# A change to a kernel

A Trainium2 kernel in raw Bass. Each change is traced through the code before it is run; then its result is given, and at the end why.

## The inputs

From the reference program:

~~~python
D_MODEL = 1024
BATCH = 1
SEQ = 256
DEPTH = 1
D_MIX = D_MODEL
ATTN_WIDTH = D_MIX // 2
CONV_WIDTH = D_MIX - ATTN_WIDTH
N_HEADS = 8
HEAD_DIM = ATTN_WIDTH // N_HEADS
CONV_KERNEL = 31
MOBA_BLOCK = 256
MOBA_TOPK = 3
Q_CHUNK = 64
ROPE_THETA = 10000.0
D_FF = -(-8 * D_MODEL // (3 * 256)) * 256
EPS = 1e-6
D_IN = 3 * ATTN_WIDTH + 2 * CONV_WIDTH
DEPTH_2 = 2
CHUNK = 64
Q_BLOCK = 128
N_MIXERS = 2
N_HEADS_2 = 16
HEAD_DIM_2 = 64
D_ATT = N_HEADS_2 * HEAD_DIM_2
SSM_GROUP = 16
D_SSM = D_MODEL
N_GROUPS = D_SSM // SSM_GROUP
STATE = 64
_FF_RAW = -(-8 * D_MODEL // 3)
D_FF_2 = -(-_FF_RAW // 256) * 256
N_FOX = (DEPTH_2 + 1) // 2
N_S5 = DEPTH_2 // 2
DT_MIN = 1e-3
DT_MAX = 1e-1
_drawn_inputs = setup_inputs
def setup_inputs(seed=0):
    out = dict(first_inputs(seed))
    for name, value in second_inputs(seed + 1).items():
        if name != "x":
            out[name + "_2"] = value
    return out
def setup_inputs(seed=0):
    import zlib
    import numpy as np
    out = dict(_drawn_inputs(seed))
    spreads = {}
    factors = {'norm1_g': 3.243,
     'glu_b': 3.31,
     'q_norm_g': 8.0,
     'k_norm_g': 8.0,
     'conv_ln_g': 3.288,
     'conv_ln_b': 3.356,
     'norm2_g': 2.704,
     'fox_q_gain_2': 4.9,
     'fox_k_gain_2': 4.862,
     's5_lam_re_2': 200.0,
     'mix_post_gain_2': 12.055,
     'ffn_pre_gain_2': 7.476,
     'ffn_post_gain_2': 42.208,
     's5_log_dt_2': 54.784,
     's5_lam_im_2': 50.032,
     's5_b_re_2': 64.0,
     's5_b_im_2': 64.0,
     's5_c_re_2': 64.0,
     's5_c_im_2': 64.0}
    for name, (base, spread) in spreads.items():
        noise = np.random.default_rng([zlib.crc32(name.encode()), seed]).standard_normal(out[name].shape)
        drawn = base * np.exp(spread * noise) if base else spread * noise
        out[name] = jnp.asarray(drawn.astype(out[name].dtype))
    for name, factor in factors.items():
        out[name] = (out[name] * factor).astype(out[name].dtype)
    return out
~~~

## The kernel

This version passes the check below. Parts that the changes do not touch are left out, as marked.

~~~python
import math
from contextlib import ExitStack
import numpy as np
import concourse.bass as bass
from concourse import mybir
F32 = mybir.dt.float32
F32R = mybir.dt.float32r
BF16 = mybir.dt.bfloat16
ACT = mybir.ActivationFunctionType
ALU = mybir.AluOpType
AX = mybir.AxisListType
P = 128
TOK = 256
RT = TOK // P
D = 1024
KT = D // P
# ... lines 17 to 24 left out
TAPS = 31
TAPG = 8
# ... lines 27 to 32 stand in the diff
SC = 16
T = 8
# ... lines 35 to 37 left out
UNIT = 2048
RAW = 4
RING = 2
NEG = -3.0e38
NORMS = ("n1", "q", "k", "ln", "f1", "fp", "blk0", "blk1", "blk2", "blk3", "pm0", "f2", "pf0", "s", "pm1", "f3", "pf1")
NORM_COUNTS = {st: 1 if st in ("q", "k", "ln") or st[:3] == "blk" else RT for st in NORMS}
class Program:
# ... lines 45 to 49 left out
    KINDS = {
        "nat_ready": (("n1", "ao", "fo"), 2),
        "diag": (("s",), 2), "spread": (("s",), 1), "spread_out": (("s",), 1),
        "transposed": (("n1", "ao", "f1", "fp", "fo", "f2", "s", "f3"), 8),
        "high_ready": (("n1", "ao", "f1", "fp", "fo", "f2", "s", "yg", "f3"), 8),
        "act_ready": (("n1", "ao", "f1", "fp", "fo", "f2", "s", "yg", "f3"), 8),
        "squares": (("n1", "f1", "fp", "pm0", "f2", "pf0", "s", "pm1", "f3", "pf1"),
                    {"n1": 2, "f1": 2, "fp": 2, "pm0": 4, "f2": 2, "pf0": 4, "s": 2, "pm1": 4, "f3": 2, "pf1": 4}),
        "scale": (("pf0", "pf1"), 1), "first_var": (("pm0", "pf0", "pm1", "pf1"), RT), "second": (("o1", "f1", "o2", "f2", "o3", "f3"), 1),
        "head_sums": (("q", "k", "ln", "blk0", "blk1", "blk2", "blk3"), 1),
        "var": (NORMS, NORM_COUNTS), "rstd": (NORMS, NORM_COUNTS),
        "first": (("o1", "f1", "o2", "f2", "o3", "f3"), 1),
        "x_ready": (("f1", "fp", "pm0", "pf0", "pm1", "pf1"), 2 * RT),
        "normed": (("pm0", "pf0", "pm1", "pf1"), 2 * RT),
        "sq": (("q", "k", "blk0", "blk1", "blk2", "blk3"), 2),
        "silu": (("f1", "f2", "f3"), RT * FP), "prod": (("f1", "f2", "f3"), FP), "gturned": (("f1", "f2", "f3"), FP),
        "ghigh": (("f1", "f2", "f3"), FP), "glow": (("f1", "f2", "f3"), FP),
# ... lines 67 to 71 left out
    def resolve(self, name):
# ... lines 73 to 77 left out
        if kind in ("transposed", "high_ready", "act_ready"):
            counts["ao"] = counts["fo"] = KT // 2
            for s in ("f1", "fp", "f2", "f3"):
# ... lines 81 to 87 left out
    def past(self, name, value):
        return self.sem(name), self.resolve(name)[1] + value
    def gate_up(self, wg, wu, h, cols):
        rows = slice(512 * h, 512 * h + 512)
        return [(slice(256 * i, 256 * i + 256), w[rows, cols].rearrange("(k p) c -> p k c", p=P))
                for i, w in enumerate((wg, wu))]
    def plan_units(self):
        io = self.io
        self.units = []
        self.first = {}
# ... lines 98 to 129 left out
        fox = io["fox_w_in_2"][0]
# ... lines 131 to 142 left out
    def place(self):
# ... lines 144 to 277 left out
        self.ps = ctx.enter_context(nc.psum_tensor("ps", [P, 8, 512], F32))
# ... lines 279 to 282 left out
        self.wrawlow = at("wrawlow", [P, RAW, UNIT], F32R, self.where["wraw"])
        early = {n: at(f"early_{n}", [P, UNIT], F32R, o) for n, o in (
            ("gain", self.where["postgain0"]), ("nat", self.where["nat"]), ("c", R0 + 36864), ("a", R0 + 49152),
# ... lines 286 to 289 left out
        self.early = {}
        for name, i, buf in (("f1.up", 0, "gain"), ("f1.up", 1, "nat"), ("fox", 0, "gain"), ("fox", 1, "nat"),
                             ("o2", 2, "c"), ("o2", 3, "d"), ("f2.up", 0, "a"), ("f2.up", 1, "b"),
# ... lines 293 to 298 stand in the diff
            self.free_at.append(last.get(place, 0) if place is not None else 0)
# ... lines 300 to 302 left out
        self.landed = [s(f"raw_landed{i}") for i in range(RAW)]
        self.hi_done, self.lo_done, self.used = s("hi_done"), s("lo_done"), s("unit_used")
# ... lines 305 to 315 stand in the diff
            sp.dma_start(dst[:, :, cols], view).then_inc(self.landed[n0 % RAW], 16)
    def load_table_half(self, sp, h):
        slots = self.wraw[:, 2 - 2 * h:4 - 2 * h, :].rearrange("p s (j w) -> p (s j) w", j=2)
        half = self.Td.rearrange("p (j h q) c -> h p j (q c)", j=4, h=2)[h]
        sp.dma_start(slots, half).then_inc(self.sem(f"table_in{h}"), 16)
# ... lines 321 to 323 left out
    def split_high(self, act, n0, it=0):
        act.wait_ge(self.landed[n0 % RAW], self.landed_at[n0] + 32 * it)
        if self.free_at[n0]:
            act.wait_ge(self.used, self.free_at[n0] + 4 * it)
        act.activation(self.high_of(n0), self.wraw[:, n0 % RAW, :], ACT.Copy).then_inc(self.hi_done, 1)
    def split_low(self, dve, n0, it=0):
        n = n0 + 4 * it
        dve.wait_ge(self.hi_done, n + 1)
        dve.tensor_tensor(self.low_of(n0), self.wraw[:, n0 % RAW, :],
                          self.high_of(n0).bitcast(F32), ALU.subtract).then_inc(self.lo_done, 1)
    def load_first(self, sp, view):
        for k in range(4):
            done = self.landed[0] if k == 3 else self.sem(f"first_landed{k}")
            sp.dma_start(self.wraw[:, 0, 512 * k:512 * k + 512], view[:, k, :]).then_inc(done, 16)
# ... lines 338 to 342 left out
    def low_piece(self, dve, n, i, count):
        cols = slice(i * UNIT // count, (i + 1) * UNIT // count)
        done = self.lo_done if i == count - 1 else self.sem(f"unit{n}_low")
# ... lines 346 to 351 left out
    def mm_features(self, pe, n0, bank, it=0, ready=None, order=range(KT), middle=None, late=None):
        pe.wait_ge(self.lo_done, n0 + 4 * it + 1)
        high, low = self.high_of(n0), self.low_of(n0)
        for f in range(2):
            out = self.ps[:, bank, f * TOK:(f + 1) * TOK]
            for i, k in enumerate(order):
                if late and f == 0 and i in late:
                    late[i]()
# ... lines 360 to 362 left out
                wh, wl = high[:, c:c + P], low[:, c:c + P]
# ... lines 364 to 368 left out
        last.then_inc(self.used, 1)
    def mm_quarter(self, pe, n0, banks, half, k, ready=None, low=None, rows=range(RT), it=0):
        if low is not None:
            pe.wait_ge(*low)
        elif k == 0:
            pe.wait_ge(self.lo_done, n0 + 4 * it + 1)
        ka = 4 * half + k
        if ready is not None:
            pe.wait_ge(*self.past(ready, ka + 1))
        wh, wl = (t[:, k * 512:(k + 1) * 512] for t in (self.high_of(n0), self.low_of(n0)))
        for r in rows:
            out = self.ps[:, banks[r], :]
            xh, xl = self.actH[:, ka, r * P:(r + 1) * P], self.actL[:, ka, r * P:(r + 1) * P]
            pe.matmul(out, xh, wh, start=(ka == 0), stop=False)
            pe.matmul(out, xh, wl, start=False, stop=False)
# ... lines 384 to 402 stand in the diff
    def mm_down(self, pe, n0, base, xh, xl, ka, kn, r, k, cols):
# ... lines 404 to 406 left out
        for x, w, st, sp_ in ((h, hi, ka == 0, False), (h, lo, False, False), (l, hi, False, ka == kn - 1)):
            for c in cols:
                last = pe.matmul(self.ps[:, base + 2 * r + c, :], x, w[c], start=st, stop=sp_)
        return last
    def mm_k_pair(self, pe, n0, base, xh, xl, k0, kn, waits=(), step=1, middle=None, row_one=None):
        pe.wait_ge(self.lo_done, n0 + 1)
        order = [(k, r) for k in range(2) for r in range(RT)] if row_one is None else \
            [(k, r) for r in range(RT) for k in range(2)]
        for k, r in order:
# ... lines 416 to 420 left out
            last = self.mm_down(pe, n0, base, xh, xl, k0 + k, kn, r, k, range(2))
            if middle and (k, r) == (0, RT - 1):
                middle()
        last.then_inc(self.used, 1)
    def mm_last_rows(self, pe, units, base, xh, xl, kn, ready, name, half=None, end=None):
        k0 = {n: kn - 2 * len(units) + 2 * i for i, n in enumerate(units)}
        for n in units:
            pe.wait_ge(self.lo_done, n + 1)
            for k in range(2):
                pe.wait_ge(*ready(k0[n] + k))
                last = self.mm_down(pe, n, base, xh, xl, k0[n] + k, kn, 0, k, range(2))
        last.then_inc(self.sem(name + "_first"), 1)
        for n in units[:-1]:
            for k in range(2):
                last = self.mm_down(pe, n, base, xh, xl, k0[n] + k, kn, 1, k, range(2))
            last.then_inc(self.used, 1)
        n = units[-1]
        for c in range(2):
            for k in range(2):
                last = self.mm_down(pe, n, base, xh, xl, k0[n] + k, kn, 1, k, (c,))
# ... lines 441 to 444 left out
        last.then_inc(self.used, 1)
# ... lines 446 to 450 left out
    def keep_warm(self, pe, bank, count=WARM):
# ... lines 452 to 454 left out
    def pe_turn_scaled(self, pe, st, banks):
# ... lines 456 to 460 left out
        def late(kt):
            pe.wait_ge(*self.past(st + "_act_ready", kt - len(banks) + 1))
# ... lines 463 to 468 left out
        return late
    def pe_turn(self, pe, st, banks, n=KT):
        for r in range(RT):
            pe.wait_ge(*self.past(st + "_nat_ready", r + 1))
        for kt in range(n):
            if kt >= len(banks):
                pe.wait_ge(*self.past(st + "_act_ready", kt - len(banks) + 1))
# ... lines 476 to 479 left out
    def row_spot(self, banks, r, kt):
        c = 2 * r * P + kt % 4 // 2 * P
# ... lines 482 to 487 stand in the diff
    def act_row_turn(self, act, st, banks, r, kts, gain):
        for kt in kts:
            act.wait_ge(*self.past(st + "_transposed", KT * r + kt // 4 * 4 + 4))
            if kt % 4 >= 2:
                act.wait_ge(*self.past(st + "_act_ready", KT * r + kt - 1))
            act.activation(self.actH[:, kt, r * P:(r + 1) * P], self.row_spot(banks, r, kt), ACT.Copy,
                           scale=self.vec[:, gain + kt:gain + kt + 1]).then_inc(self.sem(st + "_high_ready"), 1)
    def dve_row_turn(self, dve, st, banks, r, kts, gain):
        for kt in kts:
            dve.wait_ge(*self.past(st + "_high_ready", KT * r + kt + 1))
            dve.scalar_tensor_tensor(self.actL[:, kt, r * P:(r + 1) * P], self.row_spot(banks, r, kt),
                                     self.vec[:, gain + kt:gain + kt + 1],
                                     self.actH[:, kt, r * P:(r + 1) * P].bitcast(F32), ALU.mult, ALU.subtract)\
               .then_inc(self.sem(st + "_act_ready"), 1)
    def pe_turn_plain(self, pe, st, ready, banks, fill_count):
        spare = self.tp_spot(KT - 1, banks)[:, (RT - 1) * P:RT * P]
        def one(kt, r):
            last = pe.transpose(self.tp_spot(kt, banks)[:, r * P:(r + 1) * P],
                                self.x[:, r, kt * P:(kt + 1) * P], self.ident[:])
            if r == RT - 1:
                last.then_inc(self.sem(st + "_transposed"), 1)
        def late(kt):
            pe.wait_ge(*self.past(st + "_act_ready", kt - 5))
            one(kt, 1)
        def first_row(part):
            pe.wait_ge(*self.past(ready, part + 1))
            for kt in ((0, 1, 2, 3), (6, 7))[part]:
                one(kt, 0)
        def rest():
            for _ in range(fill_count):
                pe.matmul(spare, self.identb[:], self.identb[:], start=True, stop=True)
            pe.wait_ge(*self.past(ready, 3))
            for kt in range(4):
                one(kt, 1)
            pe.wait_ge(*self.past(ready, 4))
            for r in range(RT):
                for kt in (4, 5):
                    one(kt, r)
        return first_row, rest, {2: lambda: late(6), 3: lambda: late(7)}
# ... lines 527 to 534 left out
    def act_turn(self, act, st, banks, n=KT, gain=None, between=None):
        for kt in range(n):
            if between and kt in between:
                between[kt]()
            act.wait_ge(*self.past(st + "_transposed", kt + 1))
            g = 1.0 if gain is None else self.vec[:, gain + kt:gain + kt + 1]
            act.activation(self.actH[:, kt, :], self.tp_spot(kt, banks), ACT.Copy, scale=g)\
               .then_inc(self.sem(st + "_high_ready"), 1)
    def dve_turn(self, dve, st, banks, n=KT, gain=None, between=None):
        for kt in range(n):
            if between and kt in between:
                between[kt]()
            dve.wait_ge(*self.past(st + "_high_ready", kt + 1))
            hi = self.actH[:, kt, :].bitcast(F32)
            if gain is None:
# ... lines 550 to 553 left out
            i.then_inc(self.sem(st + "_act_ready"), 1)
# ... lines 555 to 569 left out
    def act_pre_square(self, act, st, ready, r, out=None):
# ... lines 571 to 575 left out
    def pool_rstd(self, pool, st, mean_of, ready, cols=None, out=None):
# ... lines 577 to 606 left out
    def dve_postnorm(self, dve, st, base, gain, gain_ready, gain_value, first, turn=None):
        def norm(i):
            h = slice(512 * (i % 2), 512 * (i % 2) + 512)
            t, acc, g = self.nat[:, i // 2, h], self.ps[:, base + i, :], gain[:, h]
# ... lines 611 to 630 left out
        if turn:
            turn(0, range(4))
        dve.wait_ge(*self.past(st + "_squares", 4))
        norm(3)
        if turn:
            turn(0, range(4, KT))
# ... lines 637 to 640 left out
        if turn:
            turn(1, range(KT))
    def pair_banks(self, f0):
        return (4, 5) if f0 % 2 == 0 else (0, 1)
    def turn_bank(self, f0, at_end=False):
        return 4 if at_end else 2 + f0 % 2
    def g_tiles(self, t, f, step):
        return t[:, bass.ds(2 * f, 2), :] if step else t[:, 2 * f:2 * f + 2, :]
    def pe_gated_turn(self, pe, st, f0, it=0, f_step=0, at_end=False):
        f = f0 + f_step * it
        pe.wait_ge(*self.past(st + "_prod", f + 1))
        if f0 >= 2 and not at_end:
            pe.wait_ge(*self.past(st + "_glow", f - 1))
        bank = self.turn_bank(f0, at_end)
# ... lines 655 to 660 left out
    def pe_pair(self, pe, st, n0, f0, it=0, f_step=0):
        f = f0 + f_step * it
        banks = self.pair_banks(f0)
        if f0 >= 2:
            pe.wait_ge(*self.past(st + "_prod", f - 1))
        for h in range(2):
            for k in range(4):
                if (h, k) == (1, 2):
                    self.pe_gated_turn(pe, st, f0 - 1, it, f_step)
                self.mm_quarter(pe, n0 + h, banks, h, k, it=it)
# ... lines 671 to 681 stand in the diff
            act.wait_ge(*self.past(st + "_prod", f))
        for r in range(RT):
            act.activation(self.sg[:, 256 * r:256 * r + 256], self.ps[:, banks[r], 0:256], ACT.Silu,
                           scale=self.rx[:, r:r + 1]).then_inc(self.sem(st + "_silu"), 1)
    def act_gated_high(self, act, st, f0, it=0, f_step=0, at_end=False):
        f = f0 + f_step * it
        act.wait_ge(*self.past(st + "_gturned", f + 1))
        act.activation(self.g_tiles(self.gH, f, f_step),
                       self.ps[:, self.turn_bank(f0, at_end), :].rearrange("p (a b) -> p a b", a=2), ACT.Copy)\
           .then_inc(self.sem(st + "_ghigh"), 1)
# ... lines 692 to 701 stand in the diff
        dve.tensor_tensor(self.prod[:].rearrange("p (r c) -> p r c", r=RT),
                          self.sg[:].rearrange("p (r c) -> p r c", r=RT), self.ps[:, b:b + 2, 256:512], ALU.mult)\
           .then_inc(self.sem(st + "_prod"), 1)
    def dve_gated_low(self, dve, st, f0, it=0, f_step=0, at_end=False):
        f = f0 + f_step * it
        dve.wait_ge(*self.past(st + "_ghigh", f + 1))
        dve.tensor_tensor(self.g_tiles(self.gL, f, f_step),
                          self.ps[:, self.turn_bank(f0, at_end), :].rearrange("p (a b) -> p a b", a=2),
                          self.g_tiles(self.gH, f, f_step).bitcast(F32), ALU.subtract)\
           .then_inc(self.sem(st + "_glow"), 1)
    def over_pairs(self, eng, one, prep=None, start=0):
# ... lines 713 to 716 left out
        with eng.Fori(0, (FP - 3) // 2) as it:
            for j in range(2):
                one(6 + 2 * j, 3 + j, it, 2)
                if prep:
# ... lines 721 to 727 stand in the diff
                        (lambda b0, it, bs: self.pe_prep(pe, 4, b0, it, bs)) if prep else None, start=1)
# ... lines 729 to 742 left out
    def act_ffn(self, act, st, prep=False):
        n = self.first[st + ".up"]
        self.over_pairs(act, lambda dn, f0, it, fs: self.act_pair(act, st, n + dn, f0, it, fs),
# ... lines 746 to 752 stand in the diff
            if prep and i % 2 == 1:
                self.act_prep(act, 4, FP + i // 2)
    def dve_ffn(self, dve, st):
        n = self.first[st + ".up"]
# ... lines 757 to 763 stand in the diff
    def pool_prep(self, pool, b0, it=0, step=0):
# ... lines 765 to 787 left out
    def pe_prep(self, pe, a, b0, it=0, step=0):
# ... lines 789 to 803 left out
    def act_prep(self, act, a, b0, it=0, step=0):
# ... lines 805 to 810 left out
           .then_inc(self.sem("prep_rout"), 1)
# ... lines 812 to 822 left out
    def pe_attention(self, pe, st, heads, qt, kt, v, p, pt, sb, tb, o_at, between=None, ready=None, tail=None):
# ... lines 824 to 835 left out
        def turn(h):
            pe.wait_ge(*self.past(st + "_probs", 2 * (h + 1)))
            if h >= 2:
                pe.wait_ge(*self.past(st + "_pt", h - 1))
            for i in range(3):
                last = pe.transpose(self.ps[:, tb[h % 2], i * P:(i + 1) * P], p[:, h % 2, i * P:(i + 1) * P],
                                    self.ident[:])
            last.then_inc(self.sem(st + "_turned"), 1)
# ... lines 844 to 884 left out
    def dve_attention(self, dve, st, heads, pt, nmax, sb, tb, between=None):
# ... lines 886 to 901 left out
    def pe_heads(self, pe, st, src, heads, ready, value, banks, first_fill, between=None):
# ... lines 903 to 923 left out
    def head_copy(self, name, f, bank):
        dst, gain = {"keys": (self.kt2, FOXK), "queries": (self.qt2, FOXQ)}[name]
# ... lines 926 to 928 left out
    def act_head_copy(self, act, name, f, bank):
        ready, out, src, gain = self.head_copy(name, f, bank)
        act.wait_ge(*ready)
        act.activation(out, src, ACT.Copy, scale=gain).then_inc(self.sem(name + "_out_a"), 1)
    def dve_head_copy(self, dve, name, f, bank):
        ready, out, src, gain = self.head_copy(name, f, bank)
        dve.wait_ge(*ready)
        dve.tensor_scalar(out, src, gain, None, ALU.mult).then_inc(self.sem(name + "_out_d"), 1)
# ... lines 937 to 951 left out
    def wait(self, n=None):
# ... lines 953 to 1016 left out
    for i, part in enumerate((PI_A, PI_B, PI_C)):
# ... lines 1018 to 1115 left out
N1, N2, MIXPRE, FFNPRE, GLUB, DWB, LNG, LNB, SKIP, FOXQ, FOXK = 0, 8, 16, 32, 48, 56, 60, 64, 68, 76, 77
# ... lines 1117 to 1119 left out
def build(nc, io, out):
    with ExitStack() as ctx:
        m = Program(nc, ctx, io)
        sem, ps, first = m.sem, m.ps, m.first
# ... lines 1124 to 1127 left out
        def _(sp):
            for r in range(RT):
                sp.dma_start(m.x[:, r, :], X_IN[r * P:(r + 1) * P, :]).then_inc(sem(f"x_in{r}"), 16)
# ... lines 1131 to 1146 left out
            while n < len(m.units):
                if n in starts:
                    n = ffn(*starts[n])
                else:
                    if n == first["glu"] + 2:
                        sp.wait_ge(*m.past("t_expanded", 16 * T))
                        for h in range(2):
                            sp.wait_ge(m.lo_done, n - 2 + 2 * h)
                            m.load_table_half(sp, h)
                        sp.wait_ge(*m.past("t_used", 1))
                    if n == first["o3"]:
                        sp.wait_ge(*m.past("t_used", 2))
# ... lines 1159 to 1162 left out
                    if n == 1:
                        sp.dma_start(m.qkg[:].rearrange("p a d -> p (a d)"),
                                     io["head_gains"].to_broadcast([P, 2 * HD])).then_inc(sem("qk_in"), 16)
                        sp.dma_start(m.rope[:], io["rope"]).then_inc(sem("qk_in"), 16)
                    n += 1
            sp.wait_ge(*m.past("pf1_x_ready", 2))
            sp.dma_start(out[0, 0:P, :], m.x[:, 0, :]).then_inc(sem("stored"), 16)
            sp.wait_ge(*m.past("pf1_x_ready", 3))
            sp.dma_start(out[0, P:2 * P, 0:512], m.x[:, 1, 0:512]).then_inc(sem("stored"), 16)
            sp.wait_ge(*m.past("stored", 16 * 2))
            sp.wait_ge(*m.past("last_stored", 16))
# ... lines 1174 to 1243 left out
        def _(pe):
# ... lines 1245 to 1247 left out
            late = m.pe_turn_scaled(pe, "n1", (4, 5, 6, 7, 2, 3))
            for k in range(4):
                if k > 1:
                    late(4 + k)
                m.mm_quarter(pe, 0, (0, 1), 0, k, "n1_act_ready", (m.lo_done, 1) if k == 3 else m.past("unit0_low", k + 1))
            for k in range(4):
                m.mm_quarter(pe, 1, (0, 1), 1, k, "n1_act_ready",
                             {0: m.past("unit1_low", 1), 2: (m.lo_done, 2)}.get(k))
# ... lines 1256 to 1259 left out
            def v_quarter(i):
                m.mm_quarter(pe, first["v"] + i // 4, (0, 1), i // 4, i % 4)
# ... lines 1262 to 1308 left out
            n = first["o1"]
# ... lines 1310 to 1314 left out
            f1_turn = lambda r, part: m.pe_row_turn(pe, "f1", "f1_x_ready", ROWS_LOW, r, part)
# ... lines 1316 to 1322 stand in the diff
            m.pe_ffn(pe, "f1", f1_turn, prep=True, half=lambda: fp_turn(0, 0), end=lambda: fp_turn(0, 1))
            n = first["fox"]
            def forget_logits():
# ... lines 1326 to 1333 left out
            def forget_turned():
                pe.wait_ge(*m.past("f_out", 1))
                for r in range(RT):
# ... lines 1337 to 1344 stand in the diff
            lf = m.fl[:, 1]
# ... lines 1346 to 1349 left out
            for k in range(4):
                m.mm_quarter(pe, n + 5, (6, 7), 1, k)
# ... lines 1352 to 1370 left out
            def others_a(i):
# ... lines 1372 to 1378 left out
                m.mm_quarter(pe, n + 6 + i // 4, (6, 7), i // 4 % 2, i % 4)
            def tail_a(i):
                if i == 0:
                    m.pe_head_fill(pe, "keys", m.ka, 10, 1)
                    m.mm_quarter(pe, n + 11, (6, 7), 1, 3)
# ... lines 1384 to 1400 left out
            def others_b(i):
# ... lines 1402 to 1409 left out
                m.mm_quarter(pe, n + 12 + i // 4, (4, 5), i // 4 % 2, i % 4)
# ... lines 1411 to 1432 left out
            f2_turn = lambda r, part: m.pe_row_turn(pe, "f2", "pm0_x_ready", ROWS_LOW, r, part)
# ... lines 1434 to 1440 stand in the diff
                m.mm_features(pe, first["s"] + i, i, ready="s_act_ready" if i == 0 else None,
                              late=late if i == 0 else None)
# ... lines 1443 to 1526 left out
            pe.wait_ge(m.lo_done, n + 1)
# ... lines 1528 to 1535 left out
            last.then_inc(m.used, 1)
# ... lines 1537 to 1548 left out
        def _(act):
# ... lines 1550 to 1559 left out
            def second_unit():
# ... lines 1561 to 1569 left out
            def head_squares(st, banks, unit, sq):
                act.wait_ge(m.used, unit)
# ... lines 1572 to 1588 left out
            m.split_high(act, 5)
# ... lines 1590 to 1599 left out
            m.split_high(act, 6)
            tap_diagonals(1)
            m.split_high(act, 7)
            tap_diagonals(2)
            m.split_high(act, 8)
            act.wait_ge(*m.past("k_head_sums", 1))
            for j in range(4):
                act.wait_ge(m.used, first["u"] + 3 + j // 2)
# ... lines 1608 to 1610 left out
            m.split_high(act, 9)
            m.act_heads(act, "a1", m.qt, (0, H1), (4, 5), 0)
            m.split_high(act, 10)
            m.act_heads(act, "a1", m.kt1, (0, H1), (4, 5), H1 // 2)
            for r in range(RT):
                act.wait_ge(m.used, first["v"] + 2)
# ... lines 1617 to 1620 left out
            for h in range(H1):
# ... lines 1622 to 1626 left out
                if h == 1:
                    m.split_high(act, 11)
# ... lines 1629 to 1639 left out
            m.split_high(act, 12)
# ... lines 1641 to 1646 left out
            for half in range(2):
                act.wait_ge(*m.past("ln_normed", half + 1))
                for j in (2 * half, 2 * half + 1):
                    act.activation(m.csq[:, j, :], m.cacc[:, j, :], ACT.Silu, scale=m.vec[:, LNG + j:LNG + j + 1],
                                   bias=m.vec[:, LNB + j:LNB + j + 1]).then_inc(sem("cv_silu"), 1)
# ... lines 1652 to 1660 stand in the diff
            act.dma_start(m.wf[:], io["fox_w_in_2"][0][:, 4 * D:4 * D + H2].rearrange("(k p) c -> p k c", p=P))\
               .then_inc(sem("wf_in"), 16)
            act.dma_start(m.fb[:], io["fox_b_f_2"].to_broadcast([P, H2])).then_inc(sem("fb_in"), 16)
            def forget_high():
# ... lines 1665 to 1675 stand in the diff
            act.activation(m.fl[:, 3], m.fl[:, 2], ACT.Ln, bias=1.0).then_inc(sem("f_ln"), 1)
            n = first["fox"]
            def block_out(i, banks):
                act.wait_ge(m.used, n + 2 * i + 2)
# ... lines 1680 to 1702 left out
            for i in range(3):
                if i > 0:
                    m.split_high(act, n + 2 * i + 2)
# ... lines 1706 to 1710 left out
                if i == 0:
                    for t, name in enumerate(("mix_post_gain_2", "ffn_post_gain_2")):
                        act.dma_start(m.gb[t][:], io[name][0:1, :].to_broadcast([P, D]))\
                           .then_inc(sem(f"gain{t}_in"), 16)
# ... lines 1715 to 1721 stand in the diff
                for i in (2 * half, 2 * half + 1):
                    act.wait_ge(*m.past("fo_transposed", i + 1))
                    act.activation(m.actH[:, 2 * i:2 * i + 2, :].rearrange("p k t -> p (k t)"), ps[:, i, :], ACT.Copy)\
                       .then_inc(sem("fo_high_ready"), 1)
            for h in range(16):
                m.act_attention(act, "a2", h, m.p2, rsum, nmax, (0, 1))
                for j in units_done(h):
# ... lines 1729 to 1737 left out
                    m.split_high(act, n + j + 2)
# ... lines 1739 to 1743 left out
            m.split_high(act, n + 18)
            forgetting_high(1)
            n = first["o2"]
            def into_ffn(st, post, n, gain):
                for i in range(3):
                    m.act_post_square(act, post, 4, {"f2": "o2", "f3": "o3"}[st] + "_first", n + 4, i)
                m.act_row_turn(act, st, ROWS_LOW, 0, range(4), gain)
                m.act_post_square(act, post, 4, {"f2": "o2", "f3": "o3"}[st] + "_first", n + 4, 3)
                m.act_row_turn(act, st, ROWS_LOW, 0, range(4, KT), gain)
                if st == "f2":
# ... lines 1754 to 1760 stand in the diff
                m.split_high(act, n + i)
# ... lines 1762 to 1770 left out
            m.act_turn(act, "s", (4, 5, 6, 7, 2, 3), gain=MIXPRE + 8)
            for r in range(RT):
                m.act_pre_square(act, "s", "pf0_x_ready", r)
# ... lines 1774 to 1777 left out
            m.split_high(act, n + 2)
            m.act_spread(act, "s", 4)
            act.wait_ge(m.used, n + 1)
            act.dma_start(m.OTab[:], m.Od).then_inc(sem("o_in"), 16)
            for i in range(1, 3):
                m.split_high(act, n + 2 + i)
            m.split_high(act, n + 5)
# ... lines 1785 to 1842 left out
            for i in range(4):
                act.wait_ge(m.used, n + i + 1)
# ... lines 1845 to 1861 left out
        def _(dve):
# ... lines 1863 to 1868 left out
            def second_unit():
                for k in range(2):
                    m.low_piece(dve, 1, k, 2)
            m.dve_turn(dve, "n1", (4, 5, 6, 7, 2, 3), gain=N1,
                       between={k: first_piece(k) for k in range(4)} | {6: second_unit})
# ... lines 1874 to 1937 left out
            m.split_low(dve, 7)
            head_norm1("k", (4, 5), m.kn, 1, (1,))
            m.split_low(dve, 8)
# ... lines 1941 to 1945 left out
            m.split_low(dve, 9)
            conv(10)
            m.split_low(dve, 10)
            def conv_part(h):
                if h < 8:
                    conv((6, 10, 11, 11, 11, 11, 2, 7)[h])
                if h == 2:
                    m.split_low(dve, 11)
# ... lines 1954 to 1970 left out
            m.dve_turn(dve, "ao", (0, 1, 2), n=4, between={2: centred})
# ... lines 1972 to 1979 left out
            m.split_low(dve, 12)
# ... lines 1981 to 1985 left out
            for half in range(2):
# ... lines 1987 to 1990 left out
                m.split_low(dve, 13 + half)
            def residual(st, base, out, used, r):
                for c in range(2):
                    if r == 0:
                        dve.wait_ge(*m.past(out + "_first", 1))
                    else:
                        dve.wait_ge(*(m.past(out + "_second", 1) if c == 0 else (m.used, used)))
                    xr, acc = m.x[:, r, 512 * c:512 * c + 512], ps[:, base + 2 * r + c, :]
                    if st == "fp":
                        i = dve.scalar_tensor_tensor(xr, acc, m.rx[:, r:r + 1], xr, ALU.mult, ALU.add)
# ... lines 2001 to 2017 stand in the diff
            dve.tensor_copy(m.fT[:], ps[0:H2, 3, 0:TOK]).then_inc(sem("f_out"), 1)
            m.split_low(dve, n + 2)
# ... lines 2020 to 2024 left out
                                                m.fb[:], ALU.mult, ALU.add))
# ... lines 2026 to 2031 stand in the diff
            def head_sums(blk):
# ... lines 2033 to 2047 left out
            for i in range(3):
                if i > 0:
                    m.split_low(dve, n + 2 * i + 2)
                    head_norm(i - 1)
# ... lines 2052 to 2058 stand in the diff
                    for r in range(RT):
                        cs = ps[:, 2, H2 * r:H2 * r + H2].unsqueeze(2)
# ... lines 2061 to 2064 left out
            def others(h):
# ... lines 2066 to 2078 left out
                if h == 0:
                    m.split_low(dve, n + 7)
# ... lines 2081 to 2088 left out
                for j in units_done(7 if h == 8 else h):
                    m.split_low(dve, n + j + 2)
# ... lines 2091 to 2118 left out
            m.split_low(dve, n + 17)
            m.split_low(dve, n + 18)
            forgetting_low(1)
            n = first["o2"]
            for i in range(3, 6):
# ... lines 2124 to 2129 stand in the diff
            m.dve_turn(dve, "s", (4, 5, 6, 7, 2, 3), gain=MIXPRE + 8)
            m.dve_scale(dve, "s")
            m.split_low(dve, n + 2)
            dve.wait_ge(*m.past("s_spread_out", 1))
            by_step = m.rdiag[:].rearrange("p r t -> p (r t)").rearrange("p (c t) -> p t c", t=T)
            for i in range(4):
                dve.wait_ge(m.used, n + i + 1)
# ... lines 2137 to 2140 left out
                if i in (1, 2):
                    m.split_low(dve, n + 2 + i)
# ... lines 2143 to 2147 left out
            m.split_low(dve, n + 5)
# ... lines 2149 to 2207 left out
            for i in range(4):
# ... lines 2209 to 2211 left out
                m.split_low(dve, n + 2 + i)
# ... lines 2213 to 2215 left out
            n = first["o3"]
            for i in range(2, 6):
# ... lines 2218 to 2223 stand in the diff
       "s5_w_glu_2", "s5_w_out_2", "mix_post_gain_2", "ffn_post_gain_2", "ffn_w_gate_2", "ffn_w_up_2",
       "ffn_w_down_2"]
# ... lines 2226 to 2251 left out
def kernel(**inputs):
# ... lines 2253 to 2256 left out
    io = {name: nc.dram_tensor(f"in_{name}", a.shape, mybir.dt.from_np(a.dtype), kind="ExternalInput").ap()
# ... lines 2258 to 2262 left out
~~~

## The check

Each version is built for the chip and then run in the instruction-level simulator with its race detector on. The run must end, and the outputs must be finite and agree with the reference within bounds. A version can fail by a data race, a semaphore race, a deadlock, NaN or inf, wrong values, a read of memory that it has not written, or a refusal by the build. The simulator fills memory that was never written with NaN and refuses most reads of bytes that still belong to an earlier tile.

## Change 1, to the kernel above

~~~diff
--- before.py
+++ after.py
@@ -27,6 +27,7 @@
 SHARED = 6
 U_BANKS = (2, 3, 6, 7)
 ROWS_LOW, ROWS_HIGH = (0, 1, 2, 3), (4, 5, 6, 7)
+UNIT_BY_UNIT, ROW_BY_ROW = ((0, 0), (1, 0), (0, 1), (1, 1)), ((0, 0), (0, 1), (1, 0), (1, 1))
 WARM = 17
 VCOLS = 80
 NG = 64
@@ -293,6 +294,7 @@
                              ("f2.down", FT // 2 - 1, "d"), ("s", 0, "a"),
                              ("o3", 2, "c"), ("o3", 3, "d"), ("f3.up", 0, "a"), ("f3.up", 1, "b")):
             self.early[f[name] + i] = early[buf]
+        self.early_low = {f["s"]: early["b"]}
         self.free_at, last = [], {}
         for n in range(len(self.units)):
             place = n % RING if n not in self.early else None
@@ -305,11 +307,16 @@
     def high_of(self, n):
         return self.early[n][:] if n in self.early else self.whi[:, n % RING, :]
     def low_of(self, n):
+        if n in self.early_low:
+            return self.early_low[n][:]
         return self.wrawlow[:, n % RAW, :] if n in self.early else self.wlo[:, n % RING, :]
+    def raw_free(self, n):
+        held = n in self.early and n not in self.early_low
+        return self.used if held else self.lo_done
     def load_unit(self, sp, n0, parts, it=0):
         n = n0 + 4 * it
         if n0 >= RAW:
-            sp.wait_ge(self.used if n0 - RAW in self.early else self.lo_done, n - RAW + 1)
+            sp.wait_ge(self.raw_free(n0 - RAW), n - RAW + 1)
         width = parts[-1][0].stop
         dst = self.wraw[:, n0 % RAW, :].rearrange("p (k c) -> p k c", c=width)
         for cols, view in parts:
@@ -384,19 +391,14 @@
             last = pe.matmul(out, xl, wh, start=False, stop=(ka == KT - 1))
         if k == 3 and RT - 1 in rows:
             last.then_inc(self.used, 1)
-    def mm_first_rows(self, pe, st, n0, banks, second_row, between=None):
-        for r in range(RT):
-            for h in range(2):
-                pe.wait_ge(self.lo_done, n0 + h + 1)
-                for k in range(4):
-                    if (r, h, k) == (0, 1, 2):
-                        second_row(0)
-                    if between and (r, h, k) in between:
-                        between[(r, h, k)]()
-                    pe.wait_ge(*self.past(st + "_act_ready", KT * r + 4 * h + k + 1))
-                    self.mm_quarter(pe, n0 + h, banks, h, k, low=(self.lo_done, n0 + h + 1), rows=(r,))
-            if r == 0:
-                second_row(1)
+    def mm_first_rows(self, pe, st, n0, banks, order, between):
+        for r, h in order:
+            pe.wait_ge(self.lo_done, n0 + h + 1)
+            for k in range(4):
+                if (r, h, k) in between:
+                    between[(r, h, k)]()
+                pe.wait_ge(*self.past(st + "_act_ready", KT * r + 4 * h + k + 1))
+                self.mm_quarter(pe, n0 + h, banks, h, k, low=(self.lo_done, n0 + h + 1), rows=(r,))
     def mm_half_k(self, pe, n0, banks, half):
         for k in range(4):
             self.mm_quarter(pe, n0, banks, half, k)
@@ -482,6 +484,8 @@
         return self.ps[:, banks[kt // 4 * 2 + kt % 2], c:c + P]
     def pe_row_turn(self, pe, st, ready, banks, r, part):
         pe.wait_ge(*self.past(ready, 2 * r + part + 1))
+        if r > 0:
+            pe.wait_ge(*self.past(st + "_act_ready", 4 * part + 4))
         for kt in range(4 * part, 4 * part + 4):
             pe.transpose(self.row_spot(banks, r, kt), self.x[:, r, kt * P:(kt + 1) * P], self.ident[:])\
               .then_inc(self.sem(st + "_transposed"), 1)
@@ -671,11 +675,11 @@
     def act_pair(self, act, st, n0, f0, it=0, f_step=0):
         f = f0 + f_step * it
         banks = self.pair_banks(f0)
-        self.split_high(act, n0 + 2, it)
         if f0 > 0:
+            self.split_high(act, n0 + 2, it)
             self.act_gated_high(act, st, f0 - 1, it, f_step)
-        self.split_high(act, n0 + 3, it)
-        if f0 == 0:
+            self.split_high(act, n0 + 3, it)
+        else:
             act.wait_ge(*self.past(st + "_rstd", RT))
         act.wait_ge(self.used, n0 + 4 * it + 2)
         if f0 > 0:
@@ -692,10 +696,10 @@
     def dve_pair(self, dve, st, n0, f0, it=0, f_step=0):
         f = f0 + f_step * it
         b = self.pair_banks(f0)[0]
-        self.split_low(dve, n0 + 2, it)
         if f0 > 0:
+            self.split_low(dve, n0 + 2, it)
             self.dve_gated_low(dve, st, f0 - 1, it, f_step)
-        self.split_low(dve, n0 + 3, it)
+            self.split_low(dve, n0 + 3, it)
         dve.wait_ge(*self.past(st + "_silu", RT * f + RT))
         if f0 > 0:
             dve.wait_ge(*self.past(st + "_gturned", f))
@@ -721,7 +725,12 @@
                     prep(3 + j, it, 2)
     def pe_ffn(self, pe, st, turn, prep=False, last_units=1, half=None, end=None):
         n = self.first[st + ".up"]
-        self.mm_first_rows(pe, st, n, self.pair_banks(0), lambda part: turn(1, part))
+        if st == "f1":
+            self.mm_first_rows(pe, st, n, self.pair_banks(0), UNIT_BY_UNIT,
+                               {(0, 0, 2): lambda: turn(1, 0), (1, 0, 2): lambda: turn(1, 1)})
+        else:
+            self.mm_first_rows(pe, st, n, self.pair_banks(0), ROW_BY_ROW,
+                               {(0, 1, 2): lambda: turn(1, 0), (1, 0, 0): lambda: turn(1, 1)})
         if prep:
             self.pe_prep(pe, 4, 0)
         self.over_pairs(pe, lambda dn, f0, it, fs: self.pe_pair(pe, st, n + dn, f0, it, fs),
@@ -746,7 +755,7 @@
                         (lambda b0, it, bs: self.act_prep(act, 4, b0, it, bs)) if prep else None)
         n = self.first[st + ".down"]
         for i in range(FT // 2):
-            if n + i + 2 < len(self.units):
+            if n + i + 2 < len(self.units) and n + i + 2 != self.first["fox"] + 1:
                 self.split_high(act, n + i + 2)
             if i == 0:
                 self.act_gated_high(act, st, FP - 1, at_end=True)
@@ -757,7 +766,7 @@
         self.over_pairs(dve, lambda dn, f0, it, fs: self.dve_pair(dve, st, n + dn, f0, it, fs))
         n = self.first[st + ".down"]
         for i in range(FT // 2):
-            if n + i + 2 < len(self.units):
+            if n + i + 2 < len(self.units) and n + i + 2 != self.first["fox"] + 1:
                 self.split_low(dve, n + i + 2)
             if i == 0:
                 self.dve_gated_low(dve, st, FP - 1, at_end=True)
@@ -1316,7 +1325,7 @@
             m.mm_last_rows(pe, [n + 3], 4, m.actH, m.actL, KT, lambda ka: m.past("conv_low", ka - 3), "o1",
                            lambda: f1_turn(0, 0), lambda: f1_turn(0, 1))
             def fp_turn(r, part):
-                if (r, part) == (1, 0):
+                if (r, part) == (0, 1):
                     pe.wait_ge(*m.past("prep_rout", NBLK))
                     pe.wait_ge(*m.past("prep_kout", NBLK))
                 m.pe_row_turn(pe, "fp", "fp_x_ready", ROWS_HIGH, r, part)
@@ -1337,8 +1346,9 @@
                     last = pe.transpose(ps[:, 2, H2 * r:H2 * r + H2], m.fT[:, r * P:(r + 1) * P],
                                         idn[0:H2, 0:H2])
                 last.then_inc(sem("f_turned"), 1)
-            m.mm_first_rows(pe, "fp", n, (0, 1), lambda part: fp_turn(1, part),
-                            {(1, 1, 0): forget_logits, (1, 1, 2): forget_turned})
+            m.mm_first_rows(pe, "fp", n, (0, 1), UNIT_BY_UNIT,
+                            {(0, 0, 2): lambda: fp_turn(1, 0), (1, 0, 2): lambda: fp_turn(1, 1),
+                             (1, 1, 0): forget_logits, (1, 1, 2): forget_turned})
             for h in range(2):
                 m.mm_half_k(pe, n + 2 + h, (4, 5), h)
             pe.wait_ge(*m.past("logf", 1))
@@ -1434,7 +1444,7 @@
             m.mm_last_rows(pe, [first["o2"] + 2, first["o2"] + 3], 4, m.actH, m.actL, KT,
                            lambda ka: m.past("fo_act_ready", ka // 2 + 1), "o2",
                            lambda: f2_turn(0, 0), lambda: f2_turn(0, 1))
-            s_first, s_rest, late = m.pe_turn_plain(pe, "s", "pf0_x_ready", (4, 5, 6, 7, 2, 3), 28)
+            s_first, s_rest, late = m.pe_turn_plain(pe, "s", "pf0_x_ready", (4, 5, 6, 7, 2, 3), 40)
             m.pe_ffn(pe, "f2", f2_turn, last_units=2, half=lambda: s_first(0), end=lambda: s_first(1))
             s_rest()
             for i in range(4):
@@ -1652,9 +1662,11 @@
                 cv_high(2 * half)
                 cv_high(2 * half + 1)
                 m.split_high(act, 13 + half)
+            m.act_row_turn(act, "f1", ROWS_LOW, 0, range(KT), N2)
             m.split_high(act, 15)
-            for r in range(RT):
-                m.act_row_turn(act, "f1", ROWS_LOW, r, range(KT), N2)
+            m.act_row_turn(act, "f1", ROWS_LOW, 1, range(KT), N2)
+            m.split_high(act, 16)
+            m.split_high(act, 17)
             for r in range(RT):
                 m.act_pre_square(act, "f1", "f1_x_ready", r, m.junk1)
             m.act_ffn(act, "f1", prep=True)
@@ -1665,11 +1677,13 @@
                 act.wait_ge(*m.past("wf_in", 16))
                 act.activation(m.wfH[:], m.wf[:], ACT.Copy).then_inc(sem("wf_high"), 1)
             m.act_row_turn(act, "fp", ROWS_HIGH, 0, range(KT), MIXPRE)
+            m.split_high(act, first["fox"] + 1)
             m.act_row_turn(act, "fp", ROWS_HIGH, 1, range(KT), MIXPRE)
             forget_high()
             for r in range(RT):
                 m.act_pre_square(act, "fp", "fp_x_ready", r, m.junkp)
             m.split_high(act, first["fox"] + 2)
+            m.split_high(act, first["fox"] + 3)
             act.wait_ge(*m.past("f_abs", 1))
             act.activation(m.fl[:, 2], m.fl[:, 1], ACT.Exp, scale=-1.0).then_inc(sem("f_exp"), 1)
             act.wait_ge(*m.past("f_exp", 1))
@@ -1715,7 +1729,8 @@
                 if i == 2:
                     for f in (2, 3):
                         m.act_head_copy(act, "queries", f, f)
-                m.split_high(act, n + 2 * i + 3)
+                if i > 0:
+                    m.split_high(act, n + 2 * i + 3)
                 block_squares(i)
             def forgetting_high(half):
                 act.wait_ge(m.used, n + 15 + half)
@@ -1754,7 +1769,9 @@
                     act.wait_ge(*m.past("pm0_normed", 2 * RT))
                     act.dma_start(m.gb[0][:], io["mix_post_gain_2"][1:2, :].to_broadcast([P, D]))\
                        .then_inc(sem("gain0_in"), 16)
+                m.split_high(act, n + 6)
                 m.act_row_turn(act, st, ROWS_LOW, 1, range(KT), gain)
+                m.split_high(act, n + 7)
                 for r in range(RT):
                     m.act_pre_square(act, st, post + "_x_ready", r)
             for i in range(3, 6):
@@ -2001,17 +2018,20 @@
                     else:
                         i = dve.tensor_tensor(xr, xr, acc, ALU.add)
                     i.then_inc(sem(st + "_x_ready"), 1)
-            def add_and_turn(st, base, out, used, banks, gain):
+            def add_and_turn(st, base, out, used, banks, gain, second_unit):
                 residual(st, base, out, used, 0)
                 m.dve_row_turn(dve, st, banks, 0, range(4), gain)
                 residual(st, base, out, used, 1)
                 m.dve_row_turn(dve, st, banks, 0, range(4, KT), gain)
-                m.dve_row_turn(dve, st, banks, 1, range(KT), gain)
-            m.split_low(dve, 15)
-            add_and_turn("f1", 4, "o1", m.first["o1"] + 4, ROWS_LOW, N2)
+                m.dve_row_turn(dve, st, banks, 1, range(4), gain)
+                m.split_low(dve, second_unit)
+                m.dve_row_turn(dve, st, banks, 1, range(4, KT), gain)
+            add_and_turn("f1", 4, "o1", m.first["o1"] + 4, ROWS_LOW, N2, 15)
+            m.split_low(dve, 16)
+            m.split_low(dve, 17)
             m.dve_ffn(dve, "f1")
             n = first["fox"]
-            add_and_turn("fp", 0, "f1", n, ROWS_HIGH, MIXPRE)
+            add_and_turn("fp", 0, "f1", n, ROWS_HIGH, MIXPRE, n + 1)
             dve.wait_ge(*m.past("wf_high", 1))
             dve.tensor_tensor(m.wfL[:], m.wf[:], m.wfH[:].bitcast(F32), ALU.subtract).then_inc(sem("wf_split"), 1)
             dve.wait_ge(*m.past("f_done", 1))
@@ -2026,6 +2046,7 @@
             c.wait()
             dve.scalar_tensor_tensor(m.fl[:, 1], m.fl[:, 0], -1.0, m.fl[:, 0], ALU.mult, ALU.max)\
                .then_inc(sem("f_abs"), 1)
+            m.split_low(dve, n + 3)
             dve.wait_ge(*m.past("f_ln", 1))
             dve.scalar_tensor_tensor(m.fl[:, 1], m.fl[:, 0], 0.0, m.fl[:, 3], ALU.min, ALU.subtract)\
                .then_inc(sem("logf"), 1)
@@ -2052,7 +2073,7 @@
                 if i == 2:
                     for f in range(2):
                         m.dve_head_copy(dve, "queries", f, f)
-                else:
+                elif i == 1:
                     m.split_low(dve, n + 2 * i + 3)
                 if i == 1:
                     dve.wait_ge(*m.past("csum", 1))
@@ -2124,6 +2145,8 @@
                 m.split_low(dve, n + i)
             m.dve_postnorm(dve, "pm0", 4, m.gb[0], "gain0_in", 16, "o2_first",
                            lambda r, kts: m.dve_row_turn(dve, "f2", ROWS_LOW, r, kts, FFNPRE))
+            for i in range(6, 8):
+                m.split_low(dve, n + i)
             m.dve_ffn(dve, "f2")
             n = first["s"]
             m.dve_postnorm(dve, "pf0", 0, m.gb[1], "gain1_in", 16, "f2_first")
@@ -2218,6 +2241,8 @@
                 m.split_low(dve, n + i)
             m.dve_postnorm(dve, "pm1", 4, m.gb[0], "gain0_in", 32, "o3_first",
                            lambda r, kts: m.dve_row_turn(dve, "f3", ROWS_LOW, r, kts, FFNPRE + 8))
+            for i in range(6, 8):
+                m.split_low(dve, n + i)
             m.dve_ffn(dve, "f3")
             m.dve_postnorm(dve, "pf1", 0, m.gb[1], "gain1_in", 32, "f3_first")
 BIG = ["x", "w_in", "w_out", "w_gate", "w_up", "w_down", "fox_w_in_2", "fox_b_f_2", "fox_w_out_2", "s5_w_in_2",
~~~

### Trace

1. Hunks in order:
- UNIT_BY_UNIT and ROW_BY_ROW hold (r, h) orders.
- `early_low` moves the low part of unit s0 to buffer "b". `low_of` and `raw_free` follow it.
- `mm_first_rows` takes an order and a dict of callbacks.
- `pe_row_turn` gains an `_act_ready` wait for r > 0.
- `act_pair` and `dve_pair` stop splitting units at f0 = 0.
- `pe_ffn` picks the order by stage.
- The down loops skip fox+1.
- The prep wait of `fp_turn` moves to (0, 1), and fox uses UNIT_BY_UNIT.
- The fill count goes from 28 to 40.
- ACT and DVE splits of 15, 16, 17, fox+1, fox+3, o2+6, o2+7, o3+6 and o3+7 move.

2. Are units still split once each and in order? `hi_done` and `lo_done` are bare counts, so a swap would release the wrong unit. With `split_high(act, 15)` standing before the f1 turn and `first["o1"] + 4` as the used count, f1.up is 14.
- ACT runs 13, 14, row 0, 15, row 1, 16, 17, then pair f0 = 1 starts at n0+2 = 18.
- DVE runs 13, 14, 15 (inside row 1), 16, 17, then 18.
- At f1.down, i = 9 splits fox and i = 10 is skipped. ACT then runs fox+1, +2, +3; its loop gives +4, +5 for i = 1 and +6, +7 for i = 2.
- DVE runs fox+1 in `add_and_turn`, +2 after `f_out`, +3 after `f_abs`, then +4, +5, +6, with +7 at `others(0)`.
The counts agree, and no unit is split twice.

3. f1 on PE, UNIT_BY_UNIT.
- (0,0) waits `lo_done` 15 and act_ready 1, 2. At k = 2, turn(1,0) waits x_ready 3 and act_ready 4.
- Can DVE deliver these? It runs residual 0, row 0 kts 0..3 (act_ready 4), then residual 1 (x_ready 3, 4), which needs only o1's second row and used 14. Both come from `mm_last_rows`, ahead on PE.
- (1,0) waits act_ready 9 and 10. ACT finishes row 0, does split 15, then row 1 with transposed >= 12, which turn(1,0) supplied. DVE reaches row 1 kts 0..3 before split 15.
- At (1,0,2), turn(1,1) waits act_ready 8, already met, and brings transposed to 16.
- (0,1) waits `lo_done` 16, from DVE's split 15, which needs `hi_done` 16 from ACT before row 1.
No cycle is left in this stage.

4. Do the row 1 transposes collide with readers? `row_spot` puts row 0 in columns 0..255 and row 1 in 256..511 of the same banks. The Trainium skill's PSUM page says two engines on one bank and quadrant collide even at disjoint columns. Part 0 uses the first two banks, and the added wait is act_ready 4. DVE increments that after its own read, which itself followed ACT's `_high_ready`, so both readers of kts 0..3 have finished. Part 1 uses the other pair and waits act_ready 8. The added wait replaces what the old placement at (0,1,2) supplied, so this closes.

5. `used` and accumulation. `mm_quarter` increments at k = 3 when row 1 is included. UNIT_BY_UNIT gives unit 0 its increment after (1,0,3), after both its rows, then unit 1's after (1,1,3). Row 0 accumulates in banks[0] and row 1 in banks[1], each starting at ka = 0 and stopping at ka = 7. Splitting a row's run in two does not put two open groups in one bank. In f1, banks 4 and 5 were read by residual r = 0; act_ready 1 follows that residual on DVE.

6. Early splits and their space. Unit 16 uses high slot 0, last used by 12, and unit 17 slot 1, last used by 13; both are done with o1. Raw load 16 waits `lo_done` 13 and load 17 waits 14. For o2+6, the load waits used o2+3, because o2+2 is early with its low part in the raw slot. Load o2+7 waits used o2+4. Could ACT block PE here? ACT splits o2+6 before row 1, while PE issues both used increments in `mm_last_rows`, before any row 1 turn. SP reaches o2+8, which waits used o2+5, only after issuing +6 and +7. There is no loop. f3 follows the same pattern with o3.

7. f2 on PE is ROW_BY_ROW: turn(1,0) at (0,1,2) and turn(1,1) at (1,0,0), the old positions. Unit o2+5's low part is split by DVE before postnorm, so `lo_done` is met without waiting for +6 or +7.

8. fox. `fp_turn(0,1)` now waits `prep_rout` and `prep_kout` for NBLK. The ACT preps stand in the down loop at odd i, up to i = 9, and the turn is the `end` of the last down unit, so the wait stands behind their producers on the printed side. Moving it earlier also covers both later row 1 turns. `forget_logits` stays at (1,1,0), after turn(1,1), so DVE can finish `add_and_turn` before `wf_split`. `split_high` of fox+3 stands before the `f_abs` wait and needs only landing and old slots, whose users were f1.down units. DVE's low split before the `f_ln` wait needs only that split. ACT's exp and ln do not depend on it.

9. The riskiest move is s0's low part in "b". Writer and reader: `split_low` and `mm_features` both go through `low_of`, so the name agrees. Raw reuse: load s+4 waits `lo_done` s+1, enough because the raw slot now holds only the source. "b" last held f2.up+1's high part, whose use precedes f2.down on PE; DVE's write at f2.down i = 9 follows `hi_done`, and the gated chain it waited on puts it after that use. The next named owner is f3.up+1, much later. `act.wait_ge(m.used, n + 1)` before the OTab load guards s0's operands if that table overlaps. The lines giving the address of "b" and any other alias in that span are left out; no printed access in the span conflicts.

10. The 40 fill matmuls write only `spare`, row 1's place of kt 7, before `late(7)` rewrites it. No wait counts them, so more of them cost time only.

11. Forecast: the counts, the waits and the slots close on the printed lines. The riskiest new access is the early row 1 transpose into banks whose other half is being read, closed by the added `_act_ready` wait. An unseen alias of "b" or of a junk buffer would show as a data race. A pass is expected.

Verdict before the run: it passes the check (chance of passing: 77 in 100).

### Result

The version passed the check. It also gave the right result on a Trainium2 chip.

## Why change 1 passed

A near version failed with a data race:

~~~text
PsumBankConflict: PSUM bank conflict (core 0): PE WRITE(ps) and the earlier Activation READ(ps) both use PSUM bank 6, partitions 0-31, and nothing orders them: the earlier instruction is Activation instruction #301 and engine PE is only synchronized with Activation instructions through #300.
Prior Instruction I-6326 : ACT Activation wait:S[prep_stored1]>=337 out=[dt.float32@rsb_90_set+512:[[1024, 128], [1, 512]]] in=[dt.float32@ps_set+3072:[[4096, 128], [1, 512]], 0, 1, 0] func=ActivationFunctionType.Copy  update:S[prep_rout]++1
[cut]
~~~

From that version to this one:

~~~diff
--- before.py
+++ after.py
@@ -1326,5 +1326,5 @@
                            lambda: f1_turn(0, 0), lambda: f1_turn(0, 1))
             def fp_turn(r, part):
-                if (r, part) == (1, 0):
+                if (r, part) == (0, 1):
                     pe.wait_ge(*m.past("prep_rout", NBLK))
                     pe.wait_ge(*m.past("prep_kout", NBLK))
~~~

The fragile place is `fp_turn(0, 1)`. With `ROWS_HIGH`, part 1 transposes into banks 6 and 7, and the prep's results pass through bank 6. The near version's message names that pair: PE writes `ps` in bank 6 while an Activation instruction that increments `prep_rout` reads it, unordered, PE being synchronized only through #300 while the read is #301.

In the earlier kernel the wait stood at `(1, 0)`, yet the turn was ordered indirectly. ACT's down loop split fox+1 at i = 10, after its last prep at i = 9. DVE's `split_low` of fox+1 waited for that split, and only then did `residual` raise `fp_x_ready` to the 2 that the turn awaits. The new `!= self.first["fox"] + 1` drops that split from both loops; both halves now come after the row 0 residual, DVE's low part in `add_and_turn` and ACT's high part between its two `fp` row turns. The last ACT split behind the turn is now fox, issued at i = 9 just before the prep: likely #300.

`if (r, part) == (0, 1):` now holds the `prep_rout` and `prep_kout` waits ahead of the first write to bank 6, and PE program order covers row 1. The need for an order on one bank and quadrant comes from the message and the Trainium skill's PSUM page. How `prep_kout` uses the banks is in left-out lines.

The trace in hindsight. The forecast was right. The trace checked the count of splits, the row turns and the early buffers soundly, and step 8 met the deciding wait, finding it behind its producers. It did not see why the wait had to move: the dropped split of fox+1 had been the only printed order between the last prep and that turn. Step 11 therefore named another place as riskiest. Step 9 rested on the left-out address of "b"; the pass settles in the simulator that no unordered alias was met there, and the chip run gave the right result.

To carry over. When a change moves or drops an instruction from one engine's stream, list which later waits were ordered only through it, and check that each PSUM bank written after them is still ordered after its last reader, by a direct wait or indirectly.
